# A change to a kernel

A Trainium2 kernel in raw Bass. Each change is traced through the code before it is run; then its result is given, and at the end why.

## The inputs

From the reference program:

~~~python
D_MODEL = 1024
BATCH = 1
SEQ = 256
DEPTH = 1
HEAD_DIM = 64
DSA_HEADS = 16
DSA_KV_DIM = 64
IDX_HEADS = 8
IDX_DIM = 32
DSA_TOPK = 256
NSA_HEADS = 16
NSA_KV_HEADS = 2
NSA_GROUP = NSA_HEADS // NSA_KV_HEADS
CMP_BLOCK = 32
CMP_STRIDE = 16
SEL_BLOCK = 64
SEL_TOPN = 4
WINDOW = 512
SSD_INNER = 2 * D_MODEL
SSD_HEAD_DIM = 64
SSD_HEADS = SSD_INNER // SSD_HEAD_DIM
SSD_GROUPS = 4
SSD_HPG = SSD_HEADS // SSD_GROUPS
SSD_STATE = 128
SSD_CONV_DIM = SSD_INNER + 2 * SSD_GROUPS * SSD_STATE
CONV_WIDTH = 4
SSD_CHUNK = 128
D_FF = 4 * D_MODEL
Q_BLOCK = 128
EPS = 1e-6
NEG = -1e30
IN_SPLITS = (DSA_HEADS * HEAD_DIM, DSA_KV_DIM, DSA_KV_DIM, IDX_HEADS * IDX_DIM, IDX_DIM, IDX_HEADS,
             NSA_HEADS * HEAD_DIM, 6 * NSA_KV_HEADS * HEAD_DIM, 3 * NSA_HEADS,
             SSD_INNER, SSD_CONV_DIM, SSD_HEADS, 3 * D_MODEL)
D_IN = sum(IN_SPLITS)
DEPTH_2 = 2
EPS_RMS = 1e-6
EPS_LN = 1e-5
W_CONV = D_MODEL
CONV_K = 31
W_POOL = D_MODEL
POOL_WINDOWS = (2, 4, 8, 16)
def setup_inputs(seed=0):
    out = dict(first_inputs(seed))
    for name, value in second_inputs(seed + 1).items():
        if name != "x":
            out[name + "_2"] = value
    return out
def setup_inputs(seed=0):
    import zlib
    import numpy as np
    out = dict(_drawn_inputs(seed))
    spreads = {}
    factors = {'dsa_q_norm': 8.0,
     'dsa_k_norm': 8.0,
     'nsa_q_norm': 8.0,
     'nsa_k_norm': 8.0,
     'nsa_cmp_pos': 8.0,
     'ssd_conv_b': 3.809,
     'ssd_d': 6.833,
     'ssd_norm_g': 5.202,
     'norm2_g': 3.207,
     'norm_even_2': 7.798,
     'conv_a_b_2': 61.642,
     'ln_a_g_2': 64.0,
     'ln_a_b_2': 64.0,
     'pool_b_2': 31.372,
     'pool_scale_2': 2.826,
     'norm_odd_2': 39.04,
     'conv_c_b_2': 36.08,
     'b_rg_2': 195.674,
     'b_ig_2': 64.0,
     'final_norm_2': 23.088}
    for name, (base, spread) in spreads.items():
        noise = np.random.default_rng([zlib.crc32(name.encode()), seed]).standard_normal(out[name].shape)
        drawn = base * np.exp(spread * noise) if base else spread * noise
        out[name] = jnp.asarray(drawn.astype(out[name].dtype))
    for name, factor in factors.items():
        out[name] = (out[name] * factor).astype(out[name].dtype)
    return out
~~~

## The kernel

This version passes the check below. Parts that the changes do not touch are left out, as marked.

~~~python
from contextlib import ExitStack
import concourse.bass as bass
from concourse import mybir
F32 = mybir.dt.float32
F32R = mybir.dt.float32r
ALU = mybir.AluOpType
ACT = mybir.ActivationFunctionType
AX = mybir.AxisListType
P = 128
S = 256
NT = S // P
D = 1024
KD = D // P
HD = 64
NEG = -1e30
MARK = -3e38
TOPK = 64
SCALE = HD ** -0.5
N_CMP = 15
SSD_H = 32
FFC = 4 * D // P
LRU_H = 12
CONV_K = 31
WINDOWS = (2, 4, 8, 16)
RING = 5
HIS = 3
AHEAD = 2
TOK = 408
TOK_IW, TOK_NG, TOK_DT, TOK_DV, TOK_VS, TOK_VW = 0, 8, 56, 88, 152, 280
COLUMNS = [("norm1", 8), ("dq_g", 1), ("dk_g", 1), ("nq_g", 1), ("nk_g", 3), ("cmp_pos", 64),
           ("ssd_cw", 96), ("ssd_cb", 24), ("ssd_d", 16), ("ssd_g", 16), ("norm2", 8),
           ("even_g", 8), ("even_cw", 248), ("even_cb", 8), ("ln_g", 8), ("ln_b", 8), ("pool_b", 8),
           ("pool_s", 8), ("odd_g", 8), ("odd_cw", 48), ("odd_cb", 12), ("b_rg", 12), ("b_ig", 12),
           ("lam", 12)]
AT, _n = {}, 0
for _name, _w in COLUMNS:
    AT[_name] = _n
    _n += _w
NCOLS = _n
PHASES = [("iq", 2, 8), ("ik", 1, 8), ("dk", 1, 8), ("kc", 1, 8), ("vc", 1, 8), ("ks", 1, 8), ("kw", 1, 8),
          ("dq", 8, 8), ("nq", 8, 8), ("xbc", 24, 8), ("sz", 16, 8), ("mg", 24, 8),
          ("br_dsa", 8, 8), ("br_nsa", 8, 8), ("br_ssd", 8, 16),
          ("ff1", 32, 8), ("val_glu", 16, 8), ("b_val", 8, 8), ("b_gate", 8, 8),
          ("a_gate", 8, 8), ("pool", 8, 2), ("xr", 12, 8), ("gate", 12, 8)]
ON_VECTOR = {"br_dsa", "br_nsa", "br_ssd", "ff1", "xr"}
TOKENS = {"w_out": 4, "ff2": 16, "even_yb": 4, "even_ya": 4, "odd_out": 6}
TOKEN_TAG = {"w_out": "mix", "ff2": "ff", "even_yb": "yb", "even_ya": "ya", "odd_out": "ly"}
CLOSES = {1: "w_out", 2: "ff2", 3: "even_ya", 4: "odd_out"}
ON_POOL = {"ly": 9, "ya": 6}
TWICE = {"xbc", "sz", "a_gate", "b_gate", "gate", "pool"}
LATE_TAG = {"iq": "h0u", "ik": "h0u", "dk": "h0u", "kc": "h0u", "vc": "h0u", "ks": "h0u", "kw": "h0u", "val_glu": "h2u"}
HEAD = [("job", "iq", 0), ("job", "iq", 1), ("job", "ik", 0), ("job", "dk", 0), ("job", "kc", 0), ("job", "vc", 0),
        ("job", "ks", 0), ("job", "kw", 0)]
LATE = HEAD + [("job", "val_glu", j) for j in range(6)]
GAIN = {"h0u": "norm1", "y": "ssd_g", "h1": "norm2", "h2u": "even_g", "h3u": "odd_g"}
TURNED = {"h1": 1, "h2u": 2, "h3u": 3}
HF_ROUND = {0: 0, 2: 1, 3: 2}
PLAIN = {"b_val", "pool"}
XT, HH, HL, DQ, NQ, SZ, XB, MGA, MGB, XD = 0, 8, 16, 24, 32, 40, 56, 80, 88, 96
KCP, DK, KC, VC, KS, KW = 40, 44, 45, 46, 47, 48
WTOK, HF0 = 56, 69
WCMP = 80
RL, IDX = 96, 100
IQ, IKZ = 112, 114
XW, HST = 112, 116
HF = 116
FFH, FFL, FFR, FFS = 24, 56, 88, 92
UB, VA, TA, AC, GA, GB, BV, DP, YA, YB, YAL, YBL, SQ = 24, 33, 41, 49, 57, 65, 73, 82, 90, 98, 106, 33, 114
XC, U2, WG, H3L, GG, LA, W1, H3H, LYH, LYL = 24, 36, 48, 84, 60, 72, 96, 108, 36, 72
ARENA = 124
def opening(steps):
    out, at = [], 0
    for s in steps:
        if s[0] == "job":
            n = {name: k for name, _, k in PHASES}[s[1]]
            out += [s] * ((at + n + 7) // 8 - (at + 7) // 8)
            at += n
        elif s[0] == "tm" and s[4] == 0:
            assert at % 8 == 0
            out.append(s)
            at += 8
    assert at % 8 == 0
    return out
def schedule():
    out = []
    jobs = {name: [("job", name, i) for i in range(n)] for name, n, _ in PHASES}
    def token_parts(name):
        n = TOKENS[name]
        return [(u, t) for u in range(n) for t in range(NT)]
    def residual(q, tag=None):
        name, n = CLOSES[q], TOKENS[CLOSES[q]]
        for half in range(2):
            for u, t in token_parts(name):
                out.append(("tm", name, half, u, t))
                if half == 1 and u == 0 and tag:
                    out.append(("xt", q, 0, t))
                    if t == 1:
                        for c in range(4):
                            out.extend([("split", tag, c), ("lo", tag, c)])
                        if q > 1:
                            out.extend([("xcopy", q, 0), ("xcopy", q, 1)])
                if half == 1 and (u, t) == (n - 1, 1) and tag:
                    out.append(("xt", q, 1, 0))
                if u == n - 1:
                    out.extend([("res", name, half, t)])
                    if not tag:
                        out.append(("xg", half, t))
                    if tag is None or (half, t) != (1, 1):
                        out.append(("sq", q, half, t))
                    if not tag and half == 0:
                        out.append(("pre", t))
                    if not tag and half == 1:
                        out.append(("fin", t))
        if not tag:
            return
        out.append(("xt", q, 1, 1))
        for c in range(4, 8):
            out.extend([("split", tag, c), ("lo", tag, c)])
        out.append(("sq", q, 1, 1))
        if q > 1:
            out.extend([("xcopy", q, 2), ("xcopy", q, 3), ("stat", q)])
        else:
            out.append(("stat", q))
    out += [("spin", 20), ("fills", 0), ("units", 0)]
    for c in range(8):
        out += [("split", "h0u", c), ("lo", "h0u", c)]
    out += [("units", 1)] + [("nsq", 0, c) for c in range(8)] + [("halves",), ("fills", 1)]
    for n, job in enumerate(HEAD):
        out.append(job)
        if n == 0:
            out += [("nsum", 0, c) for c in range(8)] + [("norm", 0)]
        if n >= 1:
            out.append(("scale", HEAD[n - 1]))
        if 1 <= n <= 4:
            out += [("hf", 0, 2 * n - 2), ("hf", 0, 2 * n - 1)]
        if n == 7:
            out.append(("cmp_in", 0))
        if n >= 4:
            out += [("split", "h0", 2 * n - 8), ("split", "h0", 2 * n - 7)]
    out += [("scale", HEAD[7])]
    out += [("ksq", 0), ("ksq", 1), ("tok", 0), ("qsq", 0), ("cmp_in", 1), ("qap", 0), ("ksq", 2),
            ("tok", 1), ("qsq", 1), ("cmp_in", 2), ("cmp_in", 3), ("qap", 1)]
    keys = {0: [("cmp_mm",)], 1: [("qsq", 2)], 2: [("qap", 2), ("ksq", 3)], 3: [("qsq", 3)], 4: [("softplus",)],
            5: [("qap", 3)], 8: [("select", 0, 0)], 9: [("select", 0, 1)], 10: [("select", 0, 2)],
            11: [("select", 0, 3)]}
    for n, job in enumerate(jobs["dq"] + jobs["nq"]):
        out.append(job)
        if n >= 1:
            out.append(("qm", n - 1))
        if n % 2 == 1:
            out.append(("idx", n // 2))
        out += keys.get(n, [])
    out += [("qm", 15), ("qroot",), ("vcmp",), ("acum",)]
    soft = []
    for i in range(48 + 5):
        group = []
        for stage, lag in (("sB", 4), ("sC", 5), ("sA", 0), ("sE", 1), ("sR", 2)):
            if 0 <= i - lag < 48:
                group.append((stage, i - lag))
        group += {2: [("pA", 0)], 5: [("pB", 0)], 9: [("pT", 0), ("pA", 1)], 12: [("pB", 1)],
                  16: [("pT", 1)]}.get(i, [])
        if i in (0, 2, 4, 6):
            group.append(("select", 1, i // 2))
        soft.append(group)
    prep = [[("btr",)], [("xtr", 0)], [("xtr", 1)], [("st", 0)], [("xtr", 2)], [("st", 1)], [("xtr", 3)],
            [("st", 2)], [("xtr", 4)], [("st", 3)], [("xtr", 5)], [("xtr", 6)], [("xtr", 7)],
            [("cbt", 0), ("spread_a", 0)], [("cbt", 1), ("spread_a", 1), ("spread_a", 2)]]
    quads = []
    for i in range(16 + 4):
        group = []
        for stage, lag in (("uE", 1), ("uB", 3)):
            if 0 <= i - lag < 16:
                group.append((stage, i - lag))
        if 0 <= i - 1 < 13:
            group.append(("spread_a", i + 2))
        if 8 <= i - 4 < 16:
            for c in (2 * (i - 12), 2 * (i - 12) + 1):
                group += [("ysum", c), ("lo", "y", c)]
        if 8 <= i - 3 < 16:
            for c in (2 * (i - 11), 2 * (i - 11) + 1):
                group += [("split", "y", c), ("ysq", c)]
        quads.append(group)
    quads.append([("ynorm",)])
    filler = soft + prep + quads
    mg = jobs["mg"]
    wide = []
    wide += mg[0:4]
    for i in range(12):
        wide += [jobs["xbc"][2 * i], jobs["xbc"][2 * i + 1], mg[4 + i]]
    wide += jobs["sz"] + mg[16:24] + jobs["br_dsa"] + jobs["br_nsa"]
    at = 0
    for n, job in enumerate(wide):
        if n == 40:
            out.append(("xsilu", 23))
        out.append(job)
        if job == mg[23]:
            out += [("split", "dsa", c) for c in range(4)]
        if job[1] == "br_dsa":
            out.append(("split", "nsa", job[2]))
        want = (n + 1) * len(filler) // (len(wide) - 2)
        while at < min(want, len(filler)):
            out += filler[at]
            at += 1
        if job == mg[23]:
            out += [("split", "dsa", c) for c in range(4, 8)]
        if n >= 1 and wide[n - 1][1] == "xbc":
            out.append(("xconv", wide[n - 1][2]))
        if 40 > n >= 2 and wide[n - 2][1] == "xbc":
            out.append(("xsilu", wide[n - 2][2]))
    out += sum(filler[at:], [])
    for c in range(8):
        out += [("mgr", c), jobs["br_ssd"][c], ("split", "mix", c)]
    residual(1, "h1")
    for j in range(34):
        if j < 32:
            out += [jobs["ff1"][j], ("ffr", j)]
        if 1 <= j < 33:
            out.append(("ffsq", j - 1))
        if j >= 2:
            out.append(("split", "ff", j - 2))
    residual(2, "h2u")
    out.append(("pads",))
    pool, a_gate = jobs["pool"], jobs["a_gate"]
    even_yb = []
    for half in range(2):
        for u in range(4):
            even_yb.append([("tm", "even_yb", half, u, 0), ("tm", "even_yb", half, u, 1)])
        even_yb[-1] += [("res", "even_yb", half, 0), ("res", "even_yb", half, 1)]
    val_glu, b_val = jobs["val_glu"], jobs["b_val"]
    first = val_glu[0:6]
    for i in range(8):
        first += [b_val[i]] + val_glu[6 + 10 * i // 8:6 + 10 * (i + 1) // 8]
    normed = {1: (0, 1, 2), 2: (3, 4, 5), 3: (6, 7)}
    LATE_EVEN, done = val_glu[0:6], -1
    conv = 0
    order = first + a_gate + jobs["b_gate"] + pool
    for n, job in enumerate(order):
        if n >= 8 and order[n - 1][1] == "val_glu" and order[n - 1][2] % 2:
            out.append(("ubm", order[n - 1][2] // 2))
        out.append(job)
        if job == val_glu[1]:
            out += [("bcast", 2), ("spread", 2)]
        if len(LATE_EVEN) > done:
            if done >= 0:
                out += [("scale", LATE_EVEN[done])] + [("hf", 2, c) for c in normed.get(done, ())]
                out += [("split", "h2", c) for c in normed.get(done, ())]
            done += 1
            if done == 5:
                out.append(("scale", LATE_EVEN[5]))
                done += 1
        if n == 3 or n == 5 or n == 7:
            out.append(("ubm", n // 2 - 1))
        if n >= 5 and (n < 24 or n < 38 and n % 4 < 3):
            out.append(("econv", conv))
            conv += 1
            if conv in (7, 15, 23):
                out += [("ebias", conv // 8 * 2 + 2), ("ebias", conv // 8 * 2 + 3)]
            if conv in (11, 19, 27):
                out.append(("lt", conv // 8 - 1))
            if conv in (13, 21, 29):
                out.append(("lst", conv // 8 - 1))
        if job[1] == "b_val" and job[2] < 7:
            out.append(("winsum", job[2]))
        elif job == jobs["b_gate"][2]:
            out.append(("winsum", 7))
        elif job[1] == "pool":
            if job[2] >= 2:
                out.append(("split", "yb", job[2] - 2))
            if job[2] < 7:
                out.append(("econv", 30 + job[2] // 4, 24 + job[2]))
    out += [("split", "yb", 6), ("split", "yb", 7)]
    assert conv == 30
    out += even_yb[0] + [("lt", 3), ("lst", 3), ("lroot",)] + even_yb[1] + [("lz", b) for b in range(4)]
    out += even_yb[2] + [("lb", b) for b in (0, 2, 1, 3)] + even_yb[3]
    for c in range(8):
        out.append(("lnout", c))
        if c >= 1:
            out.append(("split", "ya", c - 1))
        if c % 2:
            out += even_yb[4 + c // 2] if c < 7 else []
    out += [("split", "ya", 7)] + even_yb[7]
    residual(3, "h3u")
    for j in range(12):
        out.append(jobs["xr"][j])
        if j == 1:
            out += [("bcast", 3), ("spread", 3)]
        if j > 0:
            out.append(("oconv", j - 1))
        if 2 <= j < 10:
            out += [("hf", 3, j - 2), ("split", "h3", j - 2)]
        if j == 11:
            out += [("uroot", h) for h in range(9)] + [("wcopy", 0)]
        elif j >= 2:
            out.append(("rgi", j - 2))
        if j >= 3:
            out.append(("lw", j - 3))
    gate = jobs["gate"]
    for j in range(12):
        out.append(gate[j])
        if j % 2 and j < 11:
            out.append(("wcopy", j // 2 + 1))
        if j < 3:
            out.append(("rgi", 9 + j))
        if j == 0:
            out.append(("oconv", 11))
        out.append(("scan", j))
        if j < 3:
            out.append(("lw", 9 + j))
        if j >= 2:
            out.append(("scanout", j - 2))
        out.append(("gact", gate[j]))
        if j == 5:
            out += [("uroot", h) for h in range(9, 12)]
        if j >= 3:
            out.append(("split", "ly", j - 3))
    out += [("scanout", 10), ("scanout", 11)] + [("split", "ly", c) for c in range(9, 12)]
    residual(4)
    splits = {}
    starts = opening(out)
    for u, s in enumerate(starts):
        if s[1] not in PLAIN:
            splits.setdefault(("units", u) if u < AHEAD else starts[u - AHEAD], []).append(("wsplit", u))
    final = []
    for s in out:
        final += splits.get(s, []) + [s]
    out = final
    assert len(set(out)) == len(out)
    return out
def psum_tenants(steps):
    turns = {"proj": [], "score": [], "turn": [], "pv": [], "mean": []}
    where = {}
    def add(group, key, readers):
        where[key] = (group, len(turns[group]))
        turns[group].append(readers)
    for s in steps:
        k = s[0]
        if k == "job":
            add("proj", s, "D" if s[1] in ON_VECTOR else "AD" if s[1] in TWICE or s[1] == "val_glu" and s[2] % 2 else "A")
        elif k == "tm" and s[3] == 0:
            add("proj", ("out", s[1], s[2], s[4]), "D")
        elif k == "xt" and s[3] == 0:
            for b in (2 * s[2], 2 * s[2] + 1):
                add("turn" if b == 0 else "pv" if b == 1 else "score", ("xT", s[1], b), "A" if s[1] > 1 else "")
        elif k == "bcast":
            add("mean", ("norm", s[1]), "A")
        elif k in ("tok", "cmp_mm", "idx", "st"):
            add("score", s, "A")
        elif k in ("sA", "pA", "cbt"):
            add("score", s, "D")
        elif k == "rgi":
            add("score", s, "AD")
        elif k == "qm":
            if s[1] == 0:
                add("mean", ("qroot",), "A")
        elif k in ("vcmp", "pT", "sB", "btr"):
            add("turn", s, "A")
        elif k == "xtr":
            add("turn", s, "D")
        elif k == "sC" and (s[1] < 16 or s[1] % 2 == 1):
            add("pv", s, "A")
        elif k == "uB":
            add("pv", s, "D")
        elif k in ("norm", "acum", "ynorm"):
            add("mean", s, "A")
        elif k == "qsq":
            add("pv", s, "A")
    return where, turns
def program(nc, x_t, x_tok, w_stream, w_tok, w_cmp, w_rgi, cols, rows, g_rows, out):
    steps = schedule()
    where, turns = psum_tenants(steps)
    slots = {"proj": 3, "score": 2, "turn": 1, "pv": 1, "mean": 1}
    blocks, first, unit_at = {}, {}, {}
    at, milestone, used, filled_at = 0, 0, {}, {}
    for s in steps:
        if s[0] == "job":
            n = next(k for name, _, k in PHASES if name == s[1])
            first[s], blocks[s] = at, n
            for b in range(at, at + n):
                if b % 8 == 7 or b == at + n - 1:
                    milestone += 1
                if b % 8 == 7:
                    used[b // 8] = milestone
            at += n
            filled_at[s] = milestone
        elif s[0] == "tm":
            _, name, fh, u, t = s
            if t == 0:
                unit_at[name, fh, u] = at // 8
                at += 8
            milestone += 1
            used[unit_at[name, fh, u]] = milestone
            if u == TOKENS[name] - 1:
                filled_at["out", name, fh, t] = milestone
    n_units = at // 8
    assert at % 8 == 0 and w_stream.shape[0] == n_units
    with ExitStack() as ctx:
        def sb(name, shape):
            return ctx.enter_context(nc.sbuf_tensor(name, shape, F32))
        def psum(name, shape):
            return ctx.enter_context(nc.psum_tensor(name, shape, F32))
        sems = {}
        def sem(name):
            if name not in sems:
                sems[name] = ctx.enter_context(nc.semaphore(name))
            return sems[name]
        def under(name, shape, back):
            return nc.alloc_sbuf_tensor_at(name, shape, F32R, offset=nc.sbuf_base - back)
        arena = sb("arena", [P, ARENA, S])
        arena_r = [under(f"arena_r{c}", [P, 4, S], (ARENA - c) * S * 4) for c in range(0, ARENA, 4)]
        ring = sb("ring", [P, RING, 8, P])
        ring_lo = under("ring_lo", [P, RING, 8, P], RING * 8 * P * 4)
        ring_hi = ctx.enter_context(nc.sbuf_tensor("ring_hi", [P, HIS, 8, P], F32R))
        par = sb("par", [P, NCOLS])
        row = sb("row", [P, 2 * SSD_H])
        tok = sb("tok", [P, NT, TOK])
        sbuf_s = sb("sbuf_s", [P, 4, 512])
        sbuf_t = sb("sbuf_t", [P, 2, 512])
        th = sb("th", [P, 3, S])
        sqb = sb("sqb", [P, 2, S])
        root = sb("root", [P, 2, S])
        rinv = sb("rinv", [P, S])
        kk_d = sb("kk_d", [P, 2, S])
        kk_s = sb("kk_s", [P, 2, 2, S])
        kk_w = sb("kk_w", [P, 2, 2, S])
        kk_c = sb("kk_c", [P, 2, 2, 32])
        kcr = sb("kcr", [P, 2, 2, 32])
        vcl = sb("vcl", [P, 4, P])
        run = sb("run", [64, P])
        wide_a = sb("wide_a", [P, 512])
        pc = arena[:, RL:RL + 2, :].rearrange("p c s -> p (c s)").rearrange("p (h n) -> p h n", n=32)
        ec = arena[:, RL + 2, :].rearrange("p (h n) -> p h n", n=16)
        rq = sb("rq", [P, 64])
        nrq = sb("nrq", [P, 64])
        pct = arena[:, IQ:IQ + 4, :].rearrange("p (t c) s -> p t (c s)", t=NT)
        bmt = kk_d[:, :, :].rearrange("p a s -> p (a s)").rearrange("p (g n) -> p g n", g=4)
        cbt = kk_s[:, :, :, :].rearrange("p t a s -> p t (a s)")
        caus = sb("caus", [P, NT, S])
        dmask = arena[:, IDX + 2:IDX + 4, :]
        ident = sb("ident", [P, P])
        ones = sb("ones", [P, P])
        mean_d = sb("mean_d", [P, P])
        mean_h = sb("mean_h", [P, P])
        upper = sb("upper", [P, P])
        cneg = sb("cneg", [P, NT, 16])
        cvis = sb("cvis", [P, NT, 16])
        icnt = sb("icnt", [P, 4, 16])
        small = sb("small", [P, 64])
        gates = sb("gates", [P, NT, 48])
        sp = sb("sp", [P, 6, 76])
        dta = sb("dta", [P, 64])
        ea = sb("ea", [P, 32])
        ac = sb("ac", [P, 96])
        dec = sb("dec", [P, 32])
        half = sb("half", [P, 188])
        lnst = sb("lnst", [P, 60])
        m8 = sb("m8", [P, 8])
        srow = sb("srow", [P, 4, 8])
        crow = row[:, 0:48].rearrange("p (r h) -> p r h", r=3)
        g_row = kk_s[:, :, :, :].rearrange("p t a s -> p (t a s)")
        diag = root[:, 0, :].rearrange("p (t n) -> p t n", t=NT)
        wtmp = kk_w[:, :, :, :].rearrange("p a b s -> p a (b s)")[:, :, 0:272]
        bank = {"proj": [psum(f"p_proj{i}", [P, 512]) for i in range(3)],
                "score": [psum(f"p_score{i}", [P, 512]) for i in range(2)],
                "turn": [psum("p_turn", [P, 512])]}
        bank["pv"] = [psum("p_pv", [P, 512])]
        bank["mean"] = [psum("p_mean", [P, 512])]
        xth = bank["mean"][0][:, 0:S]
        rin = bank["mean"][0][:, S:2 * S]
        filled = {g: sem(f"{g}_filled") for g in turns}
        gate_reads = [sum("D" in r for r in turns["proj"][:where[s][1] + 1]) for s in steps
                      if s[0] == "job" and s[1] in ("sz", "a_gate", "b_gate", "gate")]
        read = {(g, e): sem(f"{g}_read_{'act' if e == 'A' else 'dve'}") for g in turns for e in "AD"}
        w_in = [sem(f"w_in{i}") for i in range(RING)]
        def A(c, n=1):
            return arena[:, c, :] if n == 1 else arena[:, c:c + n, :]
        def R(c):
            return arena_r[c // 4][:, c % 4, :]
        def flat(c, n):
            return arena[:, c:c + n, :].rearrange("p c s -> p (c s)")
        wtok = flat(WTOK, 13)[:, 0:8 * TOK].rearrange("p (k n) -> p k n", k=8)
        wcmp = flat(WCMP, 8).rearrange("p (v m e) -> p v m e", v=2, m=16)
        kcp = flat(KCP, 4)[:, 0:2 * 32 * N_CMP].rearrange("p (v m g n) -> p v m g n", v=2, m=16, g=2)
        ikz = arena[:, IKZ:IKZ + 4, :]
        xd = [flat(XD + 8 * t, 8) for t in range(NT)]
        xw, hst = flat(XW, 4), flat(HST, 8)
        run_wide = [xw[:, 0:512], xw[:, 512:1024], wide_a[:, :]]
        run_d = nc.dram_tensor("run_d", (64, P), F32, kind="Internal").ap()
        ub = flat(UB, 9)[:, 0:8 * (S + 30)].rearrange("p (c s) -> p c s", c=8)
        wrgi = flat(WG, 12).rearrange("p (h m n) -> p h m n", h=12, m=2)
        bv = flat(BV, 9)[:, 0:8 * (S + 16)].rearrange("p (c s) -> p c s", c=8)
        def col(name, i=0):
            return par[:, AT[name] + i:AT[name] + i + 1]
        def gate_of(j):
            if j < 16:
                return A((MGA if j < 8 else MGB) + j % 8)
            return [kk_w[:, 0, 0, :], kk_w[:, 0, 1, :], kk_w[:, 1, 0, :], kk_w[:, 1, 1, :],
                    caus[:, 0, :], caus[:, 1, :], sqb[:, 1, :], root[:, 1, :]][j - 16]
        def ln_bank(b):
            return (bank["score"] + bank["turn"] + bank["pv"])[b]
        def ln_gate(c):
            return ln_bank(c % 4)[:, S * (c // 4):S * (c // 4) + S]
# ... lines 502 to 504 left out
        def lru_sum(h):
            at = (bank["turn"] + bank["pv"] + bank["score"])[h // 2 % 4]
            return at[:, S * (h % 2):S * (h % 2) + S]
        def slot(key):
            g, n = where[key]
            return bank[g][n % slots[g]][:, 0:256 if g == "mean" else 512]
        def turn(key):
            return where[key][1]
        def x_at(half, t):
            return sbuf_s[:, 2 * t + half, :]
        def turned(q, c):
            return slot(("xT", q, 2 * (c // 4) + c % 2))[:, S * (c // 2 % 2):S * (c // 2 % 2) + S]
        def stat(q, what, n=1, at=0):
            k = 8 * q + {"sum": 0, "mean": 4, "inv": 6}[what] + at
            return small[:, k:k + n]
        def out_at(half, t):
            return flat(HF + 4 * t + 2 * half, 2)
        def readers_done(eng, key):
            g, n = where[key]
            prev = n - slots[g]
            if prev >= 0:
                for e in turns[g][prev]:
                    eng.wait_ge(read[g, e], sum(e in r for r in turns[g][:prev + 1]))
        def was_read(eng, key, reader="A"):
            g, n = where[key]
            eng.wait_ge(read[g, reader], sum(reader in r for r in turns[g][:n + 1]))
# ... lines 531 to 545 left out
        def source_count(tag, c):
            return c + 1 + (8 * HF_ROUND[int(tag[1])] if tag[0] == "h" else 0)
# ... lines 548 to 553 left out
        def on_gpsimd(u):
            if unit_of[u] in ("br_dsa", "dq", "nq", "val_glu", "b_gate", "a_gate", "xr"):
                return True
            if unit_of[u] == "even_yb" and unit_half[u] == 0:
                return True
            if unit_of[u] == "iq":
                return hi_turn[u] == 1
            if unit_of[u] in ("xbc", "gate"):
                return hi_turn[u] % 3 > 0
            return hi_turn[u] % 2 == 0
# ... lines 564 to 567 left out
        def remainder(eng, u):
            eng.wait_ge(sem("w_hi_ready"), hi_turn[u])
            return eng.tensor_tensor(ring_lo[:, u % RING, :, :].rearrange("p k n -> p (k n)"),
                                     ring[:, u % RING, :, :].rearrange("p k n -> p (k n)"),
                                     ring_hi[:, hi_slot[u], :, :].rearrange("p k n -> p (k n)").bitcast(F32),
                                     ALU.subtract)
        def part_remainder(eng, tag, c):
            src, hi, lo, _, _ = parts[tag]
            eng.wait_ge(sem(f"hi_{tag}"), c + 1)
            return eng.tensor_tensor(lo(c), src(c), hi(c).bitcast(F32), ALU.subtract)
        qn = [(A(DK), S, 52), (A(KS), S, 54), (A(KW), S, 55),
              (kcr[:, 0, :, :].rearrange("p g n -> p (g n)"), 64, 53)]
        def soft(i):
            if i < 16:
                return i // 8, i % 8, kk_d[:, :, :], DQ, dmask, TOK_DV, None
            u, kind = (i - 16) // 2, (i - 16) % 2
            t, c = u // 8, u % 8
            g = c // 4
            kk = (kk_w if kind else kk_s)[:, g, :, :]
            return t, c, kk, NQ, caus, (TOK_VW if kind else TOK_VS) + 64 * g, kind + 1
        CONSTS, ZEROS, IKZ_ZEROS = 5 + 4 * 16, 21, 17
        SMALL_ZEROS = 14
# ... lines 590 to 618 left out
        def _(pool):
            consts = sem("consts")
            counts, last = {}, []
            def note(semaphore):
                n = str(semaphore.name)
                counts[n] = counts.get(n, 0) + 1
                last[:] = [semaphore, counts[n]]
            def settle():
                if last:
                    pool.wait_ge(*last)
                    last.clear()
            def link(ins):
                ins.then_inc(sem("pool_chain"), 1)
                note(sem("pool_chain"))
                settle()
            n = [0]
            def const(ins):
                ins.then_inc(consts, 1)
                note(consts)
                n[0] += 1
# ... lines 639 to 654 left out
            for s in steps:
# ... lines 656 to 697 left out
                elif k == "wsplit" and on_gpsimd(s[1]):
                    remainder(pool, s[1]).then_inc(sem("w_lo_pool"), 1); note(sem("w_lo_pool"))
                elif k == "split" and s[1] == "dsa" and s[2] % 2:
                    part_remainder(pool, s[1], s[2]).then_inc(sem("lo_dsa_pool"), 1); note(sem("lo_dsa_pool"))
                elif k == "split" and parts[s[1]][4] == "P" and s[2] < ON_POOL.get(s[1], 99):
                    part_remainder(pool, s[1], s[2]).then_inc(sem(f"lo_{s[1]}"), 1)
                    note(sem(f"lo_{s[1]}"))
# ... lines 705 to 714 left out
                elif k == "winsum":
# ... lines 716 to 721 left out
                    while reach < w:
                        dst = wtmp[:, flip, :]
                        lo = 2 * reach - 1
                        link(pool.tensor_tensor(dst[:, lo:272], src[:, lo:272], src[:, lo - reach:272 - reach],
                                                ALU.add))
                        src, reach, flip = dst, 2 * reach, 1 - flip
# ... lines 728 to 732 left out
        def _(act):
            act.dma_start(row[:, :], rows).then_inc(sem("row_in"), 16)
            counts, last = {}, []
            def note(semaphore):
                n = str(semaphore.name)
                counts[n] = counts.get(n, 0) + 1
                last[:] = [semaphore, counts[n]]
            def settle():
                if last:
                    act.wait_ge(*last)
                    last.clear()
            def link(ins):
                ins.then_inc(sem("act_chain"), 1)
                note(sem("act_chain"))
                settle()
            def take(key):
                act.wait_ge(filled[where[key][0]], turn(key) + 1)
                return slot(key)
# ... lines 751 to 753 left out
            for s in steps:
# ... lines 755 to 762 left out
                elif k == "sq":
# ... lines 764 to 767 left out
                    if q == 3 and fh == 0 and t == 0:
                        act.preload_act_table(ACT.Sqrt)
                elif k == "xcopy":
                    _, q, b = s
                    c = XT + 4 * (b // 2) + b % 2
# ... lines 773 to 797 left out
                elif k == "softplus":
# ... lines 799 to 804 left out
                    act.activation(sp[:, 1, :], sp[:, 1, :], ACT.Exp, scale=-1.0).then_inc(sem("expabs_ready"), 1); note(sem("expabs_ready"))
                elif k == "acum":
                    ps = take(s)
                    act.activation(ac[:, :], ps[:, 0:96], ACT.Copy)
# ... lines 809 to 828 left out
                elif k == "idx":
# ... lines 830 to 834 left out
                    act.activation(arena[:, RL + 2 * (i % 2):RL + 2 * (i % 2) + 2, 0:kl], ps, ACT.Relu)\
                        .then_inc(read["score", "A"], 1); note(read["score", "A"])
                elif k == "vcmp":
                    ps = take(s)
                    for b in range(2):
# ... lines 840 to 844 left out
                    ins.then_inc(read["turn", "A"], 1); note(read["turn", "A"])
                elif k == "qroot":
                    ps = take(s)
                    act.activation(root[:, 0, 0:64], ps[:, 0:64], ACT.Sqrt, bias=small[:, 0:1])\
# ... lines 849 to 884 left out
                        act.wait_ge(sem("silu_done"), j)
                    act.activation(xth, A(XB + j), ACT.Tanh).then_inc(sem("xtanh"), 1); note(sem("xtanh"))
# ... lines 887 to 922 left out
                elif k == "wsplit":
# ... lines 924 to 927 left out
                    act.activation(ring_hi[:, hi_slot[u], :, :].rearrange("p k n -> p (k n)"),
                                   ring[:, u % RING, :, :].rearrange("p k n -> p (k n)"), ACT.Copy)\
                        .then_inc(sem("w_hi_ready"), 1); note(sem("w_hi_ready"))
                elif k == "split":
                    _, tag, c = s
                    src, hi, lo, ready, _ = parts[tag]
                    if tag == "h0u":
                        if c == 0:
# ... lines 936 to 974 left out
                elif k == "lnout":
# ... lines 976 to 980 left out
                    act.activation(ln_gate(c), ln_gate(c), ACT.Tanh, bias=half[:, 8 + c:9 + c], scale=half[:, 180 + c:181 + c])\
                        .then_inc(sem("ln_tanh"), 1); note(sem("ln_tanh"))
                elif k == "uroot":
                    h = s[1]
                    act.wait_ge(sem("u_ready"), h + 1)
# ... lines 986 to 1004 left out
                elif k == "ebias":
# ... lines 1006 to 1010 left out
                    act.activation(sums[:, S * (c % 2):S * (c % 2) + S], ub[:, c, 0:S], ACT.Identity,
                                   bias=col("even_cb", c), scale=col("even_cw", CONV_K * c))\
                        .then_inc(sem("ebias_done"), 1); note(sem("ebias_done"))
                elif k == "wcopy":
                    m = s[1]
                    was_read(act, ("rgi", 11 if m >= 2 else 2 * m + 1), "D")
# ... lines 1017 to 1089 left out
        def _(dve):
            counts, last = {}, []
            def note(semaphore):
                n = str(semaphore.name)
                counts[n] = counts.get(n, 0) + 1
                last[:] = [semaphore, counts[n]]
            def settle():
                if last:
                    dve.wait_ge(*last)
                    last.clear()
            def link(ins):
                ins.then_inc(sem("dve_chain"), 1)
                note(sem("dve_chain"))
                settle()
            def pair(ins):
                ins.then_inc(sem("dve_chain"), 1)
                note(sem("dve_chain"))
                dve.wait_ge(sem("dve_chain"), counts[str(sem("dve_chain").name)] - 1)
            def take(key):
                dve.wait_ge(filled[where[key][0]], turn(key) + 1)
                return slot(key)
            zeros = [0]
            def fill(ap, value):
                dve.memset(ap, value).then_inc(sem("zeros"), 1)
                note(sem("zeros"))
                zeros[0] += 1
# ... lines 1116 to 1132 left out
            for s in steps:
                k = s[0]
                if k not in ("lo", "hf"):
                    settle()
                if k == "res":
# ... lines 1138 to 1204 left out
                elif k == "hf":
# ... lines 1206 to 1213 left out
                    dve.scalar_tensor_tensor(out=A((HF0 if q == 0 else HF) + c), in0=A(XT + c), scalar=col(g, c),
                                             in1=rin, op0=ALU.mult, op1=ALU.mult)\
                        .then_inc(sem("hf_ready"), 1); note(sem("hf_ready"))
                elif k == "lo":
                    _, tag, c = s
                    src, hi, lo, _, _ = parts[tag]
                    dve.wait_ge(sem(f"hi_{tag}"), c + 1)
                    if tag == "y":
                        dve.wait_ge(sem("ysq_ready"), c + 1)
                    dve.scalar_tensor_tensor(out=lo(c), in0=src(c), scalar=col(GAIN[tag], c),
                                             in1=hi(c).bitcast(F32), op0=ALU.mult, op1=ALU.subtract)\
                        .then_inc(sem(f"lo_{tag}"), 1); note(sem(f"lo_{tag}"))
# ... lines 1226 to 1242 left out
                elif k == "wsplit" and not on_gpsimd(s[1]):
                    remainder(dve, s[1]).then_inc(sem("w_lo_dve"), 1); note(sem("w_lo_dve"))
                elif k == "split" and (parts[s[1]][4] == "D" or s[1] == "dsa" and s[2] % 2 == 0
                                        or s[2] >= ON_POOL.get(s[1], 99)):
                    done = sem(f"lo_{s[1]}_dve") if s[1] in ON_POOL else sem(f"lo_{s[1]}")
# ... lines 1248 to 1253 left out
                elif k == "softplus":
# ... lines 1255 to 1284 left out
                    for t in range(NT):
                        dve.scalar_tensor_tensor(out=dta[:, 32 * t:32 * t + 32], in0=sp[:, 5, 32 * t:32 * t + 32],
                                                 scalar=-1.0, in1=ea[:, :], op0=ALU.mult, op1=ALU.mult)\
                            .then_inc(sem("dta_ready"), 1); note(sem("dta_ready"))
                elif k == "acum":
                    was_read(dve, s)
                    dve.tensor_tensor(dec[:, :], ac[:, 64:96], ac[:, 0:32], ALU.subtract)\
# ... lines 1292 to 1347 left out
                elif k == "select":
# ... lines 1349 to 1357 left out
                    if quarter == 3:
# ... lines 1359 to 1362 left out
                        dve.wait_ge(sem("select_done"), t + 1)
                elif k == "qroot":
                    was_read(dve, ("qroot",))
                    link(dve.reciprocal(rq[:, :], root[:, 0, 0:64]))
                    link(dve.tensor_scalar(nrq[:, :], rq[:, :], -SCALE, None, ALU.mult))
# ... lines 1368 to 1442 left out
                    dve.wait_ge(sem("xtanh"), j + 1)
                    dve.scalar_tensor_tensor(out=A(XB + j), in0=xth, scalar=1.0, in1=A(XB + j),
                                             op0=ALU.add, op1=ALU.mult).then_inc(sem("silu_done"), 1); note(sem("silu_done"))
# ... lines 1446 to 1601 left out
        def _(pe):
            pe.wait_ge(sem("zeros"), SMALL_ZEROS)
            seen = set()
            for s in steps:
# ... lines 1606 to 1639 left out
                elif k == "tm":
# ... lines 1641 to 1647 left out
                    for m in range(2):
                        c = 2 * u + m
                        if fh == 0 and t == 0:
                            if c >= ON_POOL.get(tag, 99):
                                pe.wait_ge(sem(f"lo_{tag}_dve"), c - ON_POOL[tag] + 1)
                            else:
                                pe.wait_ge(sem(f"lo_{tag}"), c + 1)
                        hi, lo = parts[tag][1](c)[:, P * t:P * t + P], parts[tag][2](c)[:, P * t:P * t + P]
                        w_hi = ring_hi[:, hi_slot[unit], 4 * m:4 * m + 4, :].rearrange("p k n -> p (k n)")
                        w_lo = ring_lo[:, unit % RING, 4 * m:4 * m + 4, :].rearrange("p k n -> p (k n)")
                        pe.matmul(slot(key), hi, w_hi, start=(c == 0), stop=False)
                        pe.matmul(slot(key), lo, w_hi, start=False, stop=False)
                        mm = pe.matmul(slot(key), hi, w_lo, start=False, stop=(c == n - 1))
                    mm.then_inc(filled["proj"], 1)
                elif k == "tok":
# ... lines 1663 to 1670 left out
                    mm.then_inc(filled["score"], 1)
                elif k == "acum":
                    readers_done(pe, s)
                    pe.wait_ge(sem("consts"), CONSTS)
                    pe.wait_ge(sem("dta_ready"), 2)
# ... lines 1676 to 1697 left out
                elif k == "idx":
# ... lines 1699 to 1704 left out
                    pe.matmul(ps, A(IQ + m)[:, P * t:P * t + P], ikz[:, 2 * pair:2 * pair + 2, 0:kl],
                              start=True, stop=True).then_inc(filled["score"], 1)
                elif k == "vcmp":
                    readers_done(pe, s)
                    was_read(pe, ("cmp_mm",))
                    pe.transpose(slot(s)[0:64, 0:64], kcr[0:64, 1, :, :].rearrange("p g n -> p (g n)"),
                                 ident[0:64, 0:64]).then_inc(filled["turn"], 1)
                elif k == "qm":
                    n = s[1]
                    key = ("qroot",)
                    if n == 0:
                        readers_done(pe, key)
# ... lines 1717 to 1784 left out
                        pe.wait_ge(sem("silu_done"), 24)
# ... lines 1786 to 1858 left out
                elif k == "job":
# ... lines 1860 to 1877 left out
                    for c in range(n):
# ... lines 1879 to 1885 left out
                        else:
# ... lines 1887 to 1894 left out
                            w_hi, w_lo = ring_hi[:, hi_slot[u], b % 8, :], ring_lo[:, u % RING, b % 8, :]
                            hi, lo = rhs[c]
                            pe.matmul(slot(s)[:, 0:S], w_hi, hi, start=(c == 0), stop=False)
                            pe.matmul(slot(s)[:, 0:S], w_hi, lo, start=False, stop=False)
                            mm = pe.matmul(slot(s)[:, 0:S], w_lo, hi, start=False, stop=(c == n - 1))
                        if b % 8 == 7 or c == n - 1:
                            mm.then_inc(filled["proj"], 1)
def kernel(**inputs):
# ... lines 1903 to 1910 left out
    def tiles(m):
        K, N = m.shape
        return m.reshape(K // 128, 128, N // 128, 128).transpose(2, 0, 1, 3)
# ... lines 1914 to 1942 left out
    def chunks(v):
        return v.reshape(-1, 128).T
    def twice(v):
        return np.concatenate([v, v]).reshape(128, 1)
# ... lines 1947 to 1970 left out
    aps = [nc.dram_tensor(k, v.shape, mybir.dt.from_np(v.dtype), kind="ExternalInput").ap() for k, v in arrays.items()]
    out = nc.dram_tensor("out_t", (128, 2, 1024), F32, kind="ExternalOutput").ap()
# ... lines 1973 to 1977 left out
~~~

## The check

Each version is built for the chip and then run in the instruction-level simulator with its race detector on. The run must end, and the outputs must be finite and agree with the reference within bounds. A version can fail by a data race, a semaphore race, a deadlock, NaN or inf, wrong values, a read of memory that it has not written, or a refusal by the build. The simulator fills memory that was never written with NaN and refuses most reads of bytes that still belong to an earlier tile.

## Change 1, to the kernel above

~~~diff
--- before.py
+++ after.py
@@ -94,11 +94,11 @@
                 out.append(("tm", name, half, u, t))
                 if half == 1 and u == 0 and tag:
                     out.append(("xt", q, 0, t))
-                    if t == 1:
-                        for c in range(4):
-                            out.extend([("split", tag, c), ("lo", tag, c)])
-                        if q > 1:
-                            out.extend([("xcopy", q, 0), ("xcopy", q, 1)])
+                if half == 1 and (u, t) == (1, 0) and tag:
+                    for c in range(4):
+                        out.extend([("split", tag, c), ("lo", tag, c)])
+                    if q > 1:
+                        out.extend([("xcopy", q, 0), ("xcopy", q, 1)])
                 if half == 1 and (u, t) == (n - 1, 1) and tag:
                     out.append(("xt", q, 1, 0))
                 if u == n - 1:
@@ -150,7 +150,7 @@
         if n % 2 == 1:
             out.append(("idx", n // 2))
         out += keys.get(n, [])
-    out += [("qm", 15), ("qroot",), ("vcmp",), ("acum",)]
+    out += [("qm", 15), ("qroot",), ("vcmp",)]
     soft = []
     for i in range(48 + 5):
         group = []
@@ -161,6 +161,8 @@
                   16: [("pT", 1)]}.get(i, [])
         if i in (0, 2, 4, 6):
             group.append(("select", 1, i // 2))
+        if i == 9:
+            group.append(("acum",))
         soft.append(group)
     prep = [[("btr",)], [("xtr", 0)], [("xtr", 1)], [("st", 0)], [("xtr", 2)], [("st", 1)], [("xtr", 3)],
             [("st", 2)], [("xtr", 4)], [("st", 3)], [("xtr", 5)], [("xtr", 6)], [("xtr", 7)],
@@ -289,7 +291,7 @@
         if 2 <= j < 10:
             out += [("hf", 3, j - 2), ("split", "h3", j - 2)]
         if j == 11:
-            out += [("uroot", h) for h in range(9)] + [("wcopy", 0)]
+            out += [("uroot", h) for h in range(4)]
         elif j >= 2:
             out.append(("rgi", j - 2))
         if j >= 3:
@@ -297,6 +299,8 @@
     gate = jobs["gate"]
     for j in range(12):
         out.append(gate[j])
+        if j == 0:
+            out += [("uroot", h) for h in range(4, 9)] + [("wcopy", 0)]
         if j % 2 and j < 11:
             out.append(("wcopy", j // 2 + 1))
         if j < 3:
~~~

### Trace

1. Hunks in diff order.
 - a) `residual`: the first four `split`/`lo` pairs and `xcopy` 0 and 1 move from after `("xt", q, 0, 1)` to after `("tm", name, 1, 1, 0)`. Touches the turned banks (`turn`, `pv`), the `hi_*`/`lo_*` counts and XT.
 - b) `("acum",)` leaves its place behind `("vcmp",)`.
 - c) `("acum",)` is appended to soft group 9. Touches the single "mean" bank, `ac`, `dec` and `dta_ready`.
 - d) After `xr` 11, only `uroot` 0..3 remain.
 - e) `uroot` 4..8 and `wcopy` 0 follow `gate` 0. Touches the `lru_sum` banks and `u_ready`.

2. Hunk a, order. In half 1 the list was tm(0,0), xt0, tm(0,1), xt1, splits, tm(1,0). Now it is tm(0,0), xt0, tm(0,1), xt1, tm(1,0), splits. All n are at least 4, so (1,0) exists for every closing name, and each step still occurs once, as `assert len(set(out)) == len(out)` needs. The `tm` and `xt` order is unchanged, so the `proj` and `xT` tenants number as before. Each per-tag `c` still rises 0..7.

3. Can ACT now block PE? A `wsplit` is placed before its start, so the one before tm(1,0) now precedes splits 0..3 on ACT. It fills a `ring_hi` slot; with `HIS = 3` and `AHEAD = 2` the old holder, if the slots rotate, is the unit one before this one, which is finished by tm(0,1) on PE. The printed `tm` lines wait on `lo_{tag}` of the token tag (mix, ff, ya), not on the new h tag, so tm(0,1) does not need the moved splits. No cycle shows. The `xt` and `wsplit` waits are partly left out.

4. Hunks b and c, tenants. "mean" has one slot, shared in order by `norm`, `qroot`, `acum`, `ynorm` and the later `bcast` ones. `acum` still falls after `qroot` and before `ynorm`, so turn numbers keep their order. The consumers `xtr`, `st`, `spread_a`, `uE` and `uB` sit in `prep` or `quads`, after all 53 soft groups. `dta_ready` comes from `softplus` in the `dq`/`nq` loop, earlier. So the producer and consumer side closes.

5. The mean bank has a second, untabled user: `xth = bank["mean"][0][:, 0:S]`. `xsilu` writes it on ACT, `act.activation(xth, A(XB + j), ACT.Tanh)`, and reads it on DVE, `in0=xth`, then increments `silu_done`. It is not in `psum_tenants`. `slot` for "mean" returns columns 0:256, and `acum` fills at least columns 0:96 of that (`ps[:, 0:96]` is among what ACT reads). Those bytes overlap `xth`. Question: do any `xsilu` steps now come before `acum`?

6. Placement by hand. `filler` has 53 + 15 + 21 = 89 groups; `wide` has 4 + 36 + 16 + 8 + 8 + 8 = 80 jobs; `want = (n + 1) * 89 // 78`.
 - n=5: 6. n=6: 623//78 = 7. n=7: 712//78 = 9. n=8: 801//78 = 10.
 - Group 9 is therefore emitted at n=8.
 - `wide[4]` = xbc 0, `wide[5]` = xbc 1, `wide[6]` = mg 4, `wide[7]` = xbc 2, `wide[8]` = xbc 3.
 - `xsilu` is issued for `wide[n - 2]`: n=6 gives `xsilu` 0, n=7 gives `xsilu` 1, n=9 gives `xsilu` 2.
 So `xsilu` 0 and 1 precede `acum`; before the change all 24 followed it. In the passing order the ACT copy of `acum` precedes the first Tanh on ACT, a strict FIFO.

7. Which waits hold PE's `acum` behind `xsilu` 1? The printed ones are `readers_done(pe, s)`, `consts` at CONSTS, and `dta_ready` at 2. `readers_done` looks at the previous mean tenant, `qroot`, read by ACT long before. None names `xtanh` or `silu_done`. The rest of the `acum` body is left out, but it had no need of such a wait when `acum` came first.

8. Could an earlier PE wait order it indirectly? Take PE steps between `xsilu` 1 (end of n=7) and `acum`.
 - Job xbc 3 (n=8): `proj` has 3 slots, so it waits for readers of the job at n=5, xbc 1. If those are `xconv` 1, that step is emitted at n=6, before `xsilu` 1. Its weight remainder step was placed before the n=6 job.
 - `sB` 5 then `pT` 0 share the one `turn` bank: `pT` 0 waits for ACT's read of `sB` 5. If ACT takes it in its `sB` step, that lies after Tanh 1 in ACT's queue. So the Tanh write of `xth` may be covered.
 - The DVE read of `xth` by `xsilu` 1 is another matter. ACT next waits on `silu_done` only at `xsilu` 2, at n=9.
 - `sA` 9 and `pA` 1 use `score`, two slots: `pA` 1 waits for the D read of `sA` 8. If DVE reads in the `sA` step, that is group 8, emitted at n=7 before `xsilu` 1, so it gives no order. If DVE reads in the `sE` step, group 9, DVE's in-order queue and `settle()` would put it after silu 1. These DVE bodies are left out.
 On the printed lines, PE's write has no stated ordering after the DVE read of `xth` for j=1.

9. Effect: PE may write at least columns 0:96 of the mean bank while DVE reads columns 0:256 of it. The Trainium skill's page on PSUM says that two engines on one bank and quadrant at the same time raise a collision, and nothing arbitrates. Even without overlap in time, `acum` could replace Tanh values before silu 1 consumes them. The semaphores count correctly, so this is an access race, not a stall.

10. After `acum`: ACT copies `ac` at n=8 and writes Tanh 2 at n=9, on the same queue, so that side is as before. `dec` on DVE waits `was_read(dve, s)`. Nothing else found there.

11. Hunks d and e. In the list, `uroot` 4..8 now come after `lw` 8 and the `gate` 0 job and before `rgi` 9 and `scan` 0. `uroot` waits `u_ready` at h + 1; waiting later cannot ask for more. `rgi` 9 still follows `uroot` 8 in the list. `scan` 0 and `gact` for `gate` 0 still follow. `wcopy` 0 waits for `rgi` 1's D read, long past, and stays before `wcopy` 1. The consumers' own waits are left out; no reversal of producer and consumer shows.

12. Weighing. Hunks a, d and e only move work later, with order kept among dependants. Hunk c lets a PE write land in a bank that `xsilu` 0 and 1 are already using outside the tenant table, with no printed wait between `silu_done` 2 and `acum`. The only rescue would be an indirect chain through the left-out softmax lines on DVE. The forecast is that the race detector reports PE's `acum` write against the DVE read of `xth`.

Verdict before the run: it fails with a data race (chance of passing: 14 in 100).

### Result

The version failed with a data race.

~~~text
PsumBankConflict: PSUM bank conflict (core 0): PE WRITE(p_mean) and the earlier DVE READ(p_mean) both use PSUM bank 7, partitions 0-31, and nothing orders them: the earlier instruction is DVE instruction #245 and engine PE is only synchronized with DVE instructions through #243.
Prior Instruction I-4633 : DVE TensorScalarPtr wait:S[xtanh]>=2 out=[dt.float32@arena_set+14592:[[31744, 128], [1, 256]]] in=[dt.float32@p_mean_set:[[512, 128], [1, 256]], 1, dt.float32@arena_set+14592:[[31744, 128], [1, 256]]] op0=AluOpType.add reverse0=False op1=AluOpType.mult reverse1=False apply_transpose=False is_tensor_scalar_addr=False is_scalar_tensor_tensor=True is_tensor_tensor_scan=False negate_second_output=False  update:S[silu_done]++1
Current Instruction I-8641 :  PE Matmult wait:S[dta_ready]>=2 out=[dt.float32@p_mean_set:[[512, 128], [1, 64]]] in=[dt.float32@dta_set:[[64, 128], [1, 64]], dt.float32@upper_set:[[128, 128], [1, 128]]] start_tensor_calc=True stop_tensor_calc=True tile_size=(128, 128) tile_position=(0, 0) 
~~~

## Trying a fix

Steps 7 to 9 found it: PE's `acum` matmul writes `p_mean`, while DVE #245, the `xsilu` 1 read waiting `xtanh` at 2, lies beyond PE's #243. The repair makes PE wait for `silu_done` at 2, which keeps `acum` in soft group 9.

~~~diff
--- before.py
+++ after.py
@@ -1676,4 +1676,5 @@
                 elif k == "acum":
                     readers_done(pe, s)
+                    pe.wait_ge(sem("silu_done"), 2)
                     pe.wait_ge(sem("consts"), CONSTS)
                     pe.wait_ge(sem("dta_ready"), 2)
~~~

Only `xsilu` 0 and 1 precede `acum`, so a count of 2 covers both reads and, through `xtanh`, both Tanh writes. Tanh 2 follows ACT's `acum` copy, so later increments cannot race with the wait. Both silu steps come earlier in the list, so no cycle is expected. The remaining risk is a second fault behind this one, in the left-out `acum` consumers or in the moved `uroot` and `split` steps; it is smaller than the case for a pass. Chance of passing: 77 in 100.

The patched version passed the check.

The run confirms that `silu_done` at 2 orders `acum` behind both `xth` uses; the patched version was not run on a chip. The patch cures the fault and keeps group 9. It gives up any overlap of PE's `acum` with `xsilu` 0 and 1. The literal 2 is tied to that place and would need a new count if `acum` moved past an `xsilu` step. Hunks a, d and e passed together with it, none alone.

## Why change 1 failed

The deciding rule comes from the message: an access to a PSUM bank must be ordered against another engine's earlier access to the same bank and partition quadrant, here bank 7 and partitions 0-31. `readers_done(pe, s)` waits only for reads listed in `psum_tenants`. Before the change every `xsilu` followed `acum`: ACT's `take` waits for PE's fill, and ACT's later Tanh, which precedes the DVE read, follows that copy.

The PSUM page of the Trainium skill says the hardware neither arbitrates nor stalls and colliding reads return wrong data. A chip is exposed too whenever the two coincide, and a matmul landing earlier would overwrite Tanh values (not run).

The trace in hindsight. Step 8 decided it: after steps 5 to 7 found the untabled `xth` and the positions n=7 and n=8, it followed PE's possible indirect waits and left the DVE read for j=1 uncovered. The recount gives 89 filler groups, 80 wide jobs and group 9 at n=8, as written.

Step 8 rested on left-out DVE bodies ("If DVE reads in the `sE` step"); the message settles that no such chain reaches that read. Steps 3 and 11 also rested on left-out waits. The patched version adds one wait in PE's `acum` and leaves hunks a, d and e as they were, so together they pass the simulator's check.

To carry over. When a step that uses a PSUM bank is moved in a schedule, search for every view of that bank outside the slot table. Work out by position whether the moved step now stands on the other side of such a use by another engine, and whether a wait, direct or through a chain, orders the two.
